# Feed-forward up stage: seven-product columns widened to 3..20, token sums moved to the Vector engine, hand-over to down reordered, filler matmuls after pooling

A Trainium2 kernel in raw Bass, reviewed for correctness before it was run.

## The reference

~~~python
import math
import jax, jax.numpy as jnp
from jax import lax
import numpy as np
D_MODEL = 1024
BATCH = 1
SEQ = 512
DEPTH = 4
N_MIXERS = 3
N_ATTN_LAYERS = (DEPTH + 2) // 3
N_CONV_LAYERS = (DEPTH + 1) // 3
N_POOL_LAYERS = DEPTH // 3
N_HEADS = 8
HEAD_DIM = D_MODEL // N_HEADS // 2
ROT_DIM = HEAD_DIM // 4
ROPE_THETA = 500000.0
Q_BLOCK = 128
LAMBDA_STD = 0.1
CONV_WIDTH = 31
POOL_WINDOWS = (2, 4, 8, 16)
N_POOL_GROUPS = len(POOL_WINDOWS)
POOL_GROUP = D_MODEL // N_POOL_GROUPS
D_FF = int(math.ceil(8 * D_MODEL / 3 / 256) * 256)
ALPHA = float((2 * DEPTH) ** 0.25)
BETA = float((8 * DEPTH) ** -0.25)
LN_EPS = 1e-5
kernel_name = 'hybrid_diffattn_conformer_pool_deepnorm'
def _layer_norm(x, g, b):
    x32 = x.astype(jnp.float32)
    mu = jnp.mean(x32, axis=-1, keepdims=True)
    var = jnp.mean(jnp.square(x32 - mu), axis=-1, keepdims=True)
    y = (x32 - mu) * lax.rsqrt(var + LN_EPS) * g.astype(jnp.float32) + b.astype(jnp.float32)
    return y.astype(x.dtype)
def _rms_norm(x, g):
    x32 = x.astype(jnp.float32)
    y = x32 * lax.rsqrt(jnp.mean(jnp.square(x32), axis=-1, keepdims=True) + LN_EPS) * g.astype(jnp.float32)
    return y.astype(x.dtype)
def _rope_tables(seq, dtype):
    inv_freq = ROPE_THETA ** (-jnp.arange(0, ROT_DIM, 2, dtype=jnp.float32) / ROT_DIM)
    pos = jnp.arange(seq, dtype=jnp.float32)
    ang = pos[:, None] * inv_freq[None, :]
    return jnp.cos(ang).astype(dtype), jnp.sin(ang).astype(dtype)
def _partial_rope(x, cos, sin):
    half = ROT_DIM // 2
    c = cos[None, :, None, None, :]
    s = sin[None, :, None, None, :]
    x1 = x[..., :half]
    x2 = x[..., half:ROT_DIM]
    return jnp.concatenate([x1 * c - x2 * s, x2 * c + x1 * s, x[..., ROT_DIM:]], axis=-1)
def _diff_attention(x, wqkv, wo, lam, subln_g, cos, sin, lambda_init):
    B, S, _ = x.shape
    qkv = x @ wqkv
    q, k, v = jnp.split(qkv, 3, axis=-1)
    q = _partial_rope(q.reshape(B, S, N_HEADS, 2, HEAD_DIM), cos, sin)
    k = _partial_rope(k.reshape(B, S, N_HEADS, 2, HEAD_DIM), cos, sin)
    v = v.reshape(B, S, N_HEADS, 2 * HEAD_DIM)
    lam32 = lam.astype(jnp.float32)
    lam_full = (jnp.exp(jnp.sum(lam32[0] * lam32[1])) - jnp.exp(jnp.sum(lam32[2] * lam32[3]))
                + lambda_init)
    scale = HEAD_DIM ** -0.5
    n_blocks = S // Q_BLOCK
    q_blocks = q.reshape(B, n_blocks, Q_BLOCK, N_HEADS, 2, HEAD_DIM).transpose(1, 0, 2, 3, 4, 5)
    starts = jnp.arange(n_blocks, dtype=jnp.int32) * Q_BLOCK
    k_pos = jnp.arange(S, dtype=jnp.int32)
    def one_block(args):
        q_blk, start = args
        s = jnp.einsum('bqhmd,bkhmd->bhmqk', q_blk, k).astype(jnp.float32) * scale
        q_pos = start + jnp.arange(Q_BLOCK, dtype=jnp.int32)
        causal = k_pos[None, :] <= q_pos[:, None]
        s = jnp.where(causal, s, -1e30)
        p = jax.nn.softmax(s, axis=-1)
        a = p[:, :, 0] - lam_full * p[:, :, 1]
        return jnp.einsum('bhqk,bkhe->bqhe', a.astype(v.dtype), v)
    o = lax.map(one_block, (q_blocks, starts))
    o = o.transpose(1, 0, 2, 3, 4).reshape(B, S, N_HEADS, 2 * HEAD_DIM)
    o = _rms_norm(o, subln_g) * (1.0 - lambda_init)
    return o.reshape(B, S, N_HEADS * 2 * HEAD_DIM) @ wo
def _conformer_conv(x, pw1_w, pw1_b, dw_w, dw_b, ln_g, ln_b, pw2_w, pw2_b):
    h = x @ pw1_w + pw1_b
    a, gate = jnp.split(h, 2, axis=-1)
    h = a * jax.nn.sigmoid(gate)
    h = lax.conv_general_dilated(
        h, dw_w[:, None, :].astype(h.dtype), window_strides=(1,),
        padding=[(CONV_WIDTH - 1, 0)],
        dimension_numbers=('NWC', 'WIO', 'NWC'),
        feature_group_count=D_MODEL) + dw_b
    h = jax.nn.silu(_layer_norm(h, ln_g, ln_b))
    return h @ pw2_w + pw2_b
def _multiscale_pool(x, pool_w, pool_b, pool_scale):
    B, S, D = x.shape
    x32 = x.astype(jnp.float32)
    csum = jnp.concatenate([jnp.zeros((B, 1, D), jnp.float32), jnp.cumsum(x32, axis=1)], axis=1)
    t_idx = jnp.arange(S, dtype=jnp.int32)
    outs = []
    for g, w in enumerate(POOL_WINDOWS):
        cg = csum[..., g * POOL_GROUP:(g + 1) * POOL_GROUP]
        upper = cg[:, 1:]
        lower = jnp.concatenate([jnp.zeros((B, w - 1, POOL_GROUP), jnp.float32),
                                 cg[:, :S - w + 1]], axis=1)
        count = jnp.minimum(t_idx + 1, w).astype(jnp.float32)[None, :, None]
        outs.append((upper - lower) / count)
    pooled = (jnp.concatenate(outs, axis=-1) - x32).astype(x.dtype)
    y = jnp.einsum('bsgc,gcd->bsgd', pooled.reshape(B, S, N_POOL_GROUPS, POOL_GROUP), pool_w)
    return (y.reshape(B, S, D) + pool_b) * pool_scale
def _swiglu(x, w13, w2):
    h = x @ w13
    g, u = jnp.split(h, 2, axis=-1)
    return (jax.nn.silu(g) * u) @ w2
def setup_inputs(seed: int = 0) -> dict:
    key = jax.random.key(seed)
    ks = jax.random.split(key, 24)
    D = D_MODEL
    f32 = jnp.float32
    nrm = lambda k, shape, s: jax.random.normal(k, shape, f32) * s
    return {
        'x': nrm(ks[0], (BATCH, SEQ, D), 1.0),
        'attn_wqkv': nrm(ks[1], (N_ATTN_LAYERS, D, 3 * D), D ** -0.5),
        'attn_wo': nrm(ks[2], (N_ATTN_LAYERS, D, D), BETA * D ** -0.5),
        'attn_lambda': nrm(ks[3], (N_ATTN_LAYERS, 4, HEAD_DIM), LAMBDA_STD),
        'attn_subln_g': 1.0 + nrm(ks[4], (N_ATTN_LAYERS, 2 * HEAD_DIM), 0.02),
        'conv_pw1_w': nrm(ks[5], (N_CONV_LAYERS, D, 2 * D), D ** -0.5),
        'conv_pw1_b': nrm(ks[6], (N_CONV_LAYERS, 2 * D), 0.02),
        'conv_dw_w': nrm(ks[7], (N_CONV_LAYERS, CONV_WIDTH, D), CONV_WIDTH ** -0.5),
        'conv_dw_b': nrm(ks[8], (N_CONV_LAYERS, D), 0.02),
        'conv_ln_g': 1.0 + nrm(ks[9], (N_CONV_LAYERS, D), 0.02),
        'conv_ln_b': nrm(ks[10], (N_CONV_LAYERS, D), 0.02),
        'conv_pw2_w': nrm(ks[11], (N_CONV_LAYERS, D, D), BETA * D ** -0.5),
        'conv_pw2_b': nrm(ks[12], (N_CONV_LAYERS, D), 0.02),
        'pool_w': nrm(ks[13], (N_POOL_LAYERS, N_POOL_GROUPS, POOL_GROUP, POOL_GROUP), BETA * POOL_GROUP ** -0.5),
        'pool_b': nrm(ks[14], (N_POOL_LAYERS, D), 0.02),
        'pool_scale': 1.0 + nrm(ks[15], (N_POOL_LAYERS, D), 0.1),
        'ffn_w13': nrm(ks[16], (DEPTH, D, 2 * D_FF), D ** -0.5),
        'ffn_w2': nrm(ks[17], (DEPTH, D_FF, D), BETA * D_FF ** -0.5),
        'ln1_g': 1.0 + nrm(ks[18], (DEPTH, D), 0.02),
        'ln1_b': nrm(ks[19], (DEPTH, D), 0.02),
        'ln2_g': 1.0 + nrm(ks[20], (DEPTH, D), 0.02),
        'ln2_b': nrm(ks[21], (DEPTH, D), 0.02),
    }
def reference(x, attn_wqkv, attn_wo, attn_lambda, attn_subln_g,
              conv_pw1_w, conv_pw1_b, conv_dw_w, conv_dw_b, conv_ln_g, conv_ln_b,
              conv_pw2_w, conv_pw2_b, pool_w, pool_b, pool_scale,
              ffn_w13, ffn_w2, ln1_g, ln1_b, ln2_g, ln2_b):
    cos, sin = _rope_tables(x.shape[1], x.dtype)
    for i in range(DEPTH):
        mixer, j = i % N_MIXERS, i // N_MIXERS
        if mixer == 0:
            lambda_init = 0.8 - 0.6 * math.exp(-0.3 * i)
            h = _diff_attention(x, attn_wqkv[j], attn_wo[j], attn_lambda[j], attn_subln_g[j],
                                cos, sin, lambda_init)
        elif mixer == 1:
            h = _conformer_conv(x, conv_pw1_w[j], conv_pw1_b[j], conv_dw_w[j], conv_dw_b[j],
                                conv_ln_g[j], conv_ln_b[j], conv_pw2_w[j], conv_pw2_b[j])
        else:
            h = _multiscale_pool(x, pool_w[j], pool_b[j], pool_scale[j])
        x = _layer_norm(ALPHA * x + h, ln1_g[i], ln1_b[i])
        x = _layer_norm(ALPHA * x + _swiglu(x, ffn_w13[i], ffn_w2[i]), ln2_g[i], ln2_b[i])
    return x
_drawn_inputs = setup_inputs
def setup_inputs(seed=0):
    import zlib
    import numpy as np
    out = dict(_drawn_inputs(seed))
    spreads = {}
    factors = {'attn_lambda': 5.94,
     'attn_subln_g': 22.256,
     'conv_pw1_b': 8.0,
     'conv_dw_b': 8.0,
     'conv_ln_g': 24.937,
     'conv_ln_b': 23.495,
     'conv_pw2_b': 4.548,
     'pool_b': 4.57,
     'pool_scale': 3.584}
    for name, (base, spread) in spreads.items():
        noise = np.random.default_rng([zlib.crc32(name.encode()), seed]).standard_normal(out[name].shape)
        drawn = base * np.exp(spread * noise) if base else spread * noise
        out[name] = __import__('jax').numpy.asarray(drawn.astype(out[name].dtype))
    for name, factor in factors.items():
        out[name] = (out[name] * factor).astype(out[name].dtype)
    return out
~~~

## The kernel before

This version passed the check below.

Parts that the change does not touch are left out, as marked.

~~~python
import math
from contextlib import ExitStack
import numpy as np
import concourse.bass as bass
from concourse import mybir
D, SEQ, DEPTH = 1024, 512, 4
P = 128
KD = D // P
TB = SEQ // P
BANK = 512
HEADS, HD = 8, 64
ROT = HD // 4
CONV_W = 31
PAD = CONV_W - 1
WINDOWS = (2, 4, 8, 16)
DFF = int(math.ceil(8 * D / 3 / 256) * 256)
FC = DFF // P
ALPHA = float((2 * DEPTH) ** 0.25)
EPS = 1e-5
RING = 4
LEAD = 2
TAIL = 4
ORDER = (2, 3, 0, 1)
UNIT = 8 * P
IN_ORDER = (0, 1, 2, 3)
PE_TAPS = (10, 10, 10, 10, 10, 10, 10, 10)
DIAGS = 16
FREE_TAPS = 4
SEVEN_FROM, SEVEN_TO = 4, 20
SEVENS = SEVEN_TO - SEVEN_FROM
HALF = SEQ // 2
MIXER = ("attention", "convolution", "pooling")
UNITS = {"attention": (("v", KD), ("qk", 2 * HEADS), ("wo", KD)),
         "convolution": (("pw1", 2 * KD), ("pw2", KD)),
         "pooling": ()}
def lambda_init(i):
    return 0.8 - 0.6 * math.exp(-0.3 * i)
def tap_starts(stream):
    starts = [0]
    for c in range(stream, KD, 2):
        starts.append(starts[-1] + CONV_W - PE_TAPS[c])
    return starts
def order_of(n):
    around_pooling = n // 2 < DEPTH and (MIXER[n // 2 % 3] == "pooling" and n % 2 == 0
                                         or n % 2 == 1 and n // 2 + 1 < DEPTH and MIXER[(n // 2 + 1) % 3] == "pooling")
    return IN_ORDER if around_pooling else ORDER
def to_pooling(b):
    return b % 2 == 0 and 0 < b < 2 * DEPTH and MIXER[b // 2 % 3] == "pooling"
def turned_before(b):
    return sum(TB for k in range(b) if not to_pooling(k))
def first_units():
# ... lines 52 to 57 left out
AHEAD = 2
AHEAD_STAGES = ("v", "pw1", "up")
# ... lines 60 to 85 left out
FORM_NUMBER = {f: n + 1 for n, f in enumerate(form_order())}
FORMS = len(FORM_NUMBER)
G_A1, G_S1, G_S23, G_A22, G_S4 = range(5)
FORM_GROUP = {"A11": G_A1, "A12": G_A1, "S1": G_S1, "S2": G_S23, "S3": G_S23, "A22": G_A22, "S4": G_S4}
FORM_PLACE = {"A11": (0, 0), "A12": (0, 1), "S2": (1, 0), "S3": (1, 1), "A22": (2, 0), "S4": (2, 1), "S1": (3, 0)}
# ... lines 91 to 107 left out
C_IDENT, C_MASK, C_COS, C_SIN = 0, P, 2 * P, 2 * P + SEQ
C_ALL = C_SIN + SEQ
GROUPS = len(WINDOWS)
EDGE = max(WINDOWS)
B_FIRST, B_EDGE = GROUPS * P, 2 * GROUPS * P
B_ALL = B_EDGE + GROUPS * EDGE
def build(nc, x, wqkv, wo, lam, pw1, cln_g, cln_b, pw2, pw2_b, pool_w, pool_b, pool_s, w13, w2, g1, b1, g2, b2,
          columns, constants, bands, out):
    f32, f32r, bf16 = mybir.dt.float32, mybir.dt.float32r, mybir.dt.bfloat16
    ALU, ACT, AX = mybir.AluOpType, mybir.ActivationFunctionType, mybir.AxisListType
# ... lines 118 to 120 left out
    def sb(name, shape, dt=f32):
        return ctx.enter_context(nc.sbuf_tensor(name, shape, dt))
    def sem(name):
        return ctx.enter_context(nc.semaphore(name))
# ... lines 125 to 196 left out
    ps = ctx.enter_context(nc.psum_tensor("ps", [P, 8, BANK], f32))
    T_BANK, S_BANK = 3, 4
# ... lines 199 to 280 left out
    def _(sp):
# ... lines 282 to 310 left out
        def load_up(i):
            u0 = unit0[i, "up"]
            for c in range(FC):
                for h in range(2):
                    u = u0 + 2 * c + h
                    src = by_columns(w13[i], h * DFF + c * P)
                    if SEVEN_FROM <= c - 2 < SEVEN_TO:
                        p = SEVENS * i + c - 2 - SEVEN_FROM
                        sp.wait_ge(form_lo[G_S4], p + 1)
                        sp.wait_ge(form_lo[G_S1], p + 1)
                        sp.dma_start(raw[:, u % RING, :].rearrange("p (k n) -> p k n", n=P), src).then_inc(raw_loaded[u % RING], 16)
                    else:
# ... lines 323 to 354 left out
        for h in range(2):
            sp.wait_ge(x_new, TB * 2 * DEPTH + h)
            sp.dma_start(out[t * P:(t + 1) * P, h * BANK:(h + 1) * BANK], x_nat[:, t, h * BANK:(h + 1) * BANK]).then_inc(stored, 16)
        sp.wait_ge(stored, 16 * (TB + 1))
    @block.gpsimd
    def _(pool):
        nc.gpsimd.memset(neg_half[:, :], -0.5).then_inc(setup_pool, 1)
        pool.wait_ge(raw_loaded[RING - 1], 16)
        pool.dma_start(cols[:, :], columns).then_inc(col_loaded, 16)
# ... lines 364 to 368 left out
        for i in range(DEPTH):
            mixer = MIXER[i % 3]
            for half, (g, b) in enumerate(((g1, b1), (g2, b2))):
# ... lines 372 to 375 left out
                pool.dma_start(ln_gb[:, 1, :], b[i:i + 1, :].to_broadcast([P, D])).then_inc(ln_loaded, 16)
                if half == 1 and i + 1 < DEPTH and MIXER[(i + 1) % 3] == "convolution":
                    j = (i + 1) // 3
                    pool.dma_start(mix_gb[:, 1, :], pw2_b[j:j + 1, :].to_broadcast([P, D])).then_inc(mix_loaded, 16)
                if half == 0 and mixer == "attention":
                    with pool.Fori(0, HEADS) as h:
                        pool.wait_ge(o_ms_done, h + (heads + 1))
                        nc.gpsimd.tensor_tensor(o_rstd[:, :], o_ms[:, :], neg_half[:, :], ALU.pow).then_inc(o_rstd_done, 1)
                    heads += HEADS
                if half == 1:
                    pool.wait_ge(xT_hi_done, turned_before(n + 1))
                    pool.wait_ge(xT_lo_done, turned_before(n + 1))
                    for r, (k0, at) in enumerate(((4, HALF), (0, HALF), (0, 0), (4, 0))):
                        nc.gpsimd.tensor_tensor(t_raw[:, r, :, :], xT_hi[:, k0:k0 + 4, at:at + HALF].bitcast(f32),
                                                xT_lo[:, k0:k0 + 4, at:at + HALF].bitcast(f32), ALU.add).then_inc(t_raw_done, 1)
                    for p in range(SEVENS):
                        m, (ug, uu) = SEVENS * i + p, seven_units(i, p)
                        top, low = raw[:, ug % RING, :], raw[:, uu % RING, :]
                        pool.wait_ge(raw_loaded[uu % RING], loaded(uu))
                        nc.gpsimd.tensor_tensor(low[:, 0:BANK], low[:, 0:BANK], low[:, BANK:2 * BANK], ALU.add).then_inc(form_sum, 1)
                        pool.wait_ge(raw_loaded[ug % RING], loaded(ug))
                        pool.wait_ge(form_sum, 4 * m + 1)
                        if m:
                            pool.wait_ge(form_lo[G_S23], m)
                        nc.gpsimd.tensor_tensor(s23[:, 0, :], low[:, 0:BANK], top[:, 0:BANK], ALU.subtract).then_inc(form_sum, 1)
                        pool.wait_ge(form_sum, 4 * m + 2)
                        nc.gpsimd.tensor_tensor(s23[:, 1, :], low[:, BANK:2 * BANK], s23[:, 0, :], ALU.subtract).then_inc(form_sum, 1)
                        pool.wait_ge(form_lo[G_A1], m + 1)
                        nc.gpsimd.tensor_tensor(top[:, BANK:2 * BANK], top[:, BANK:2 * BANK], s23[:, 0, :], ALU.subtract).then_inc(form_sum, 1)
                if to_pooling(n + 1):
                    j = (i + 1) // 3
                    pool.dma_start(mix_gb[:, 0, :], pool_s[j:j + 1, :].to_broadcast([P, D])).then_inc(mix_loaded, 16)
                    pool.dma_start(mix_gb[:, 1, :], pool_b[j:j + 1, :].to_broadcast([P, D])).then_inc(mix_loaded, 16)
                    pool.wait_ge(form_used, FORMS * (i + 1))
                    for k in range(2):
                        pool.dma_start(pool_wt[:, k, :].rearrange("p (g n) -> p g n", g=GROUPS),
# ... lines 412 to 414 left out
                    pool.wait_ge(mix_loaded, 80)
                    nc.gpsimd.tensor_tensor(mix_gb[:, 1, :], mix_gb[:, 1, :], mix_gb[:, 0, :], ALU.mult).then_inc(pool_step, 1)
                    pool.wait_ge(pool_step, steps + 1)
                    nc.gpsimd.tensor_scalar(mix_gb[:, 1, :], mix_gb[:, 1, :], 1.0 / ALPHA, 1.0, ALU.mult, ALU.mult).then_inc(pool_step, 1)
                    steps += 2
                    pool.wait_ge(pool_step, steps)
                    pool.wait_ge(ln_loaded, 32 * (n + 1))
                    nc.gpsimd.tensor_tensor(ln_gb[:, 1, :], ln_gb[:, 1, :], mix_gb[:, 1, :], ALU.add).then_inc(bias_folded, 1)
                    pool.wait_ge(pool_loaded, 64)
                    for k in range(2):
                        nc.gpsimd.tensor_tensor(pool_wt[:, k, :], pool_wt[:, k, :], mix_gb[:, 0, :], ALU.mult).then_inc(pool_scaled, 1)
                if half == 0 and mixer == "convolution":
                    pool.wait_ge(mix_loaded, 16)
# ... lines 428 to 430 left out
                    for t in ORDER:
                        nc.gpsimd.tensor_scalar(x_nat[:, t, :], x_nat[:, t, :], ALPHA, 1.0, ALU.mult, ALU.mult).then_inc(pool_step, 1)
                        steps += 1
                        pool.wait_ge(pool_step, steps)
                        nc.gpsimd.tensor_tensor(x_nat[:, t, :], x_nat[:, t, :], mix_gb[:, 1, :], ALU.add).then_inc(resid_ready, 1)
                    for s in range(TB):
                        pool.wait_ge(cvar_done, s + 1)
# ... lines 438 to 444 left out
    def _(act):
        def split_w(u, i=None, scale=RING):
            r = u % RING
            step = 0 if i is None else i * scale
            turns = 0 if i is None else i * (16 * (scale // RING))
            act.wait_ge(raw_loaded[r], turns + loaded(u))
            if slot_user_before(u) is not None:
                act.wait_ge(w_used, step + (slot_user_before(u) + 1))
            nc.scalar.activation(weight_hi(u), raw[:, r, :], ACT.Copy).then_inc(w_hi_done, 1)
        def split_a(src, slot):
            nc.scalar.activation(a_hi[:, slot, :], src, ACT.Copy).then_inc(a_hi_done, 1)
        def transposed(b, s):
# ... lines 457 to 461 left out
            else:
                nc.scalar.activation(xT_hi[:, :, t * P:(t + 1) * P], src, ACT.Copy).then_inc(xT_hi_done, 1)
        def up(i, stage, n, func, bias, ahead_of_last=None):
            u0, g0, bank = unit0[i, stage], gated_before(i, stage), up_bank(i, stage)
            which = 0 if stage == "up" else 1
            last_done = (lambda: None)
            def pair(c, it=None):
                for k in range(1 if c == 0 else 0, 2):
                    split_w(u0 + 2 * c + LEAD + k, it)
                step = 0 if it is None else it * RING
                act.wait_ge(w_used, step + (u0 + 2 * c + which + 1))
                if g0 + c >= 2:
                    act.wait_ge(gated, (0 if it is None else it * 2) + (g0 + c - 1))
                kind = dict(bias=bias(c)) if bias else {}
                nc.scalar.activation(gate[:, c % 2, :], ps[:, bank + 2 * (c % 2) + which, :], func, **kind).then_inc(gate_done, 1)
            def activated(c):
                act.wait_ge(w_used, u0 + 2 * c + which + 1)
                act.wait_ge(gated, g0 + c - 1)
                nc.scalar.activation(gate[:, c % 2, :], ps[:, bank + 2 * (c % 2) + which, :], func).then_inc(gate_done, 1)
            def turned_hi(r):
                act.wait_ge(t_sum_done, 4 * i + r + 1)
                nc.scalar.activation(t_hi[:, (T3, T1, T2, T4)[r], :, :], t_raw[:, (T3, T1, T2, T4)[r], :, :], ACT.Copy).then_inc(t_hi_done, 1)
            def form_high(p, g):
                m, (ug, uu) = SEVENS * i + p, seven_units(i, p)
                top, low = raw[:, ug % RING, :], raw[:, uu % RING, :]
                if g == G_A1:
                    act.wait_ge(raw_loaded[ug % RING], loaded(ug))
                    free, src, to = "A12", top, w_hi[:, seven_slot(i, 0), :]
                elif g == G_S1:
                    act.wait_ge(form_sum, 4 * m + 1)
# ... lines 492 to 501 left out
                if p:
                    act.wait_ge(form_used, used(i, p - 1, free))
                else:
                    act.wait_ge(w_used, u0 + 2 * SEVEN_FROM - RING + {"A12": 1, "S3": 2, "A22": 3, "S4": 3, "S1": 4}[free])
                nc.scalar.activation(to, src, ACT.Copy).then_inc(form_hi[g], 1)
            def keep_first(p):
                act.wait_ge(form_used, used(i, p, "A11"))
                if p > 1:
                    act.wait_ge(c21_done, SEVENS * i + p - 1)
                nc.scalar.activation(sums_kept(i)[0][:, p % 2, :], ps[:, seven_bank(i), 0:HALF], ACT.Copy).then_inc(kept, 1)
            def first_tokens(p):
                c = SEVEN_FROM + p
                act.wait_ge(form_used, used(i, p, "A12"))
                act.wait_ge(gated, g0 + c - 1)
                nc.scalar.activation(gate[:, c % 2, 0:HALF], ps[:, seven_bank(i), 0:HALF], func).then_inc(head_done, 1)
            def last_tokens(p):
                c = SEVEN_FROM + p
                act.wait_ge(c12_done, SEVENS * i + p + 1)
                nc.scalar.activation(gate[:, c % 2, HALF:SEQ], gate[:, c % 2, HALF:SEQ], func).then_inc(gate_done, 1)
            if bias is None:
                for c in range(2):
                    pair(c)
                act.wait_ge(w_used, u0 + AHEAD)
                turned_hi(0)
                turned_hi(1)
                split_w(u0 + 2 * SEVEN_FROM - 2)
                turned_hi(2)
                turned_hi(3)
                split_w(u0 + 2 * SEVEN_FROM - 1)
                activated(SEVEN_FROM - 2)
                form_high(0, G_A1)
                form_high(0, G_S23)
                activated(SEVEN_FROM - 1)
                form_high(0, G_A22)
                form_high(0, G_S4)
                form_high(0, G_S1)
                keep_first(0)
                first_tokens(0)
                for p in range(1, SEVENS):
                    form_high(p, G_A1)
                    form_high(p, G_S1)
                    form_high(p, G_S23)
                    keep_first(p)
                    form_high(p, G_A22)
                    form_high(p, G_S4)
                    last_tokens(p - 1)
                    first_tokens(p)
                after = u0 + 2 * SEVEN_TO
                act.wait_ge(form_used, used(i, SEVENS - 1, "A12"))
                split_w(after)
                act.wait_ge(form_used, used(i, SEVENS - 1, "S3"))
                split_w(after + 1)
                act.wait_ge(form_used, used(i, SEVENS - 1, "S4"))
                split_w(after + 2)
                last_tokens(SEVENS - 1)
                act.wait_ge(gated, g0 + SEVEN_TO)
                split_w(after + 3)
                activated(n - 2)
                for c in range(2):
                    act.wait_ge(gated, g0 + c + 1)
                    split_a(hid[:, c * SEQ:(c + 1) * SEQ], c)
                pair(n - 1)
            else:
                for c in range(n - 1):
                    pair(c)
                ahead_of_last()
                pair(n - 1)
        def down(i, stage, n, base, arrived):
            u0 = unit0[i, stage]
            def chunk(c, it=None):
                arrived(c, it)
                if c >= RING:
                    act.wait_ge(w_used, (0 if it is None else it * RING) + (u0 + c - RING + 1))
                src = hid[:, base + c * SEQ:base + (c + 1) * SEQ] if it is None else \
                    hid[:, bass.ds(it * (RING * SEQ) + (base + c * SEQ), SEQ)]
# ... lines 577 to 590 left out
        def blocks(i, half):
# ... lines 592 to 601 left out
            if to_pooling(b):
                act.wait_ge(a_lo_done, chunks_before(i, "down") + FC)
            elif half or MIXER[i % 3] != "pooling":
                for k in range(AHEAD):
# ... lines 606 to 624 left out
        for i in range(DEPTH):
            mixer = MIXER[i % 3]
            if mixer == "attention":
# ... lines 628 to 635 left out
                for t in range(TB):
                    if t < TB - 1:
                        act.wait_ge(v_ready, (TB - 1) * (i // 3) + t + 1)
                    else:
                        act.wait_ge(w_used, unit0[i, "v"] + KD)
                    nc.scalar.activation(v_nat[:, t, :].rearrange("p (b n) -> p b n", b=2), ps[:, 2 * t:2 * t + 2, :],
                                         ACT.Copy).then_inc(v_done, 1)
# ... lines 643 to 768 left out
    def _(dve):
# ... lines 770 to 902 left out
        for i in range(DEPTH):
            mixer = MIXER[i % 3]
            if mixer == "attention":
# ... lines 906 to 913 left out
                PER = 2 * (4 * 2 + 2)
# ... lines 915 to 1020 left out
            elif mixer == "convolution":
# ... lines 1022 to 1026 left out
                def tap(stream, m):
# ... lines 1028 to 1036 left out
                    else:
                        dve.wait_ge(chain_step[stream], m)
                        nc.vector.scalar_tensor_tensor(dws[c], src, cols[:, w:w + 1], dws[c],
                                                       ALU.mult, ALU.add).then_inc(chain_step[stream], 1)
                def glued(c):
                    dve.wait_ge(gate_done, g0 + c + 1)
                    dve.wait_ge(w_used, u0 + 2 * c + 1)
                    b = col["pw1_b", 0] + c
                    at = c * (PAD + SEQ) + PAD
                    nc.vector.scalar_tensor_tensor(hid[:, at:at + SEQ], ps[:, up_bank(i, "pw1") + 2 * (c % 2), :], cols[:, b:b + 1], gate[:, c % 2, :],
                                                   ALU.add, ALU.mult).then_inc(gated, 1)
                ALONE, PACE = 8, 6
                totals = [starts[0][-1], starts[1][-1]]
                x_at, y_at = 0, 0
                for c in range(KD):
                    for k in range(1 if c == 0 else 0, 2):
                        split_w(u0 + 2 * c + LEAD + k)
                    if c == 1:
                        dve.wait_ge(gated, g0 + 1)
                        for m in range(ALONE):
                            tap(0, m)
# ... lines 1058 to 1060 left out
                    if c >= 2:
                        dve.wait_ge(gated, g0 + c)
                        for m in range(PACE):
                            tap(1, y_at + m)
                            tap(0, x_at + m)
                        x_at, y_at = x_at + PACE, y_at + PACE
                    if c < KD - 1:
                        glued(c)
                dve.wait_ge(gated, g0 + KD)
                while y_at < totals[1]:
                    tap(1, y_at)
# ... lines 1072 to 1075 left out
                def centred(s, t):
# ... lines 1077 to 1080 left out
                    link(nc.vector.bn_aggr(mean_var[:, s % 2, :], stats[:, s % 2, :, :].rearrange("p h n -> p (h n)")))
                    nc.vector.tensor_scalar(var_eps[:, s % 2:s % 2 + 1], mean_var[:, s % 2, 1:2], EPS, None, ALU.add).then_inc(cvar_done, 1)
                    if s == 0:
                        dve.wait_ge(mix_loaded, 48)
                    nc.vector.scalar_tensor_tensor(z_nat(t), ps[:, 2 * t:2 * t + 2, :].rearrange("p b n -> p (b n)"),
                                                   mean_var[:, s % 2, 0:1], cln_g_rows, ALU.subtract, ALU.mult).then_inc(ccentred, 1)
                def scaled(s, t):
                    dve.wait_ge(crstd_done, s + 1)
                    dve.wait_ge(ccentred, s + 1)
                    nc.vector.scalar_tensor_tensor(z_nat(t), z_nat(t), rstd[:, s % 2:s % 2 + 1], cln_b_rows,
                                                   ALU.mult, ALU.add).then_inc(cnormed, 1)
                def back_lo(s, t):
                    dve.wait_ge(chi_done, s + 1)
                    src = ps[:, 2 * t:2 * t + 2, :].rearrange("p b (k n) -> p (b k) n", n=P)
                    at = slice(t * P, (t + 1) * P)
                    nc.vector.tensor_tensor(xT_lo[:, :, at], src, xT_hi[:, :, at].bitcast(f32), ALU.subtract).then_inc(clo_done, 1)
                w0 = unit0[i, "pw2"]
                for c in range(LEAD, RING):
# ... lines 1099 to 1111 left out
            bank = up_bank(i, "up")
            def pair(c, it=None):
                for k in range(1 if c == 0 else 0, 2):
                    split_w(u0 + 2 * c + LEAD + k, it)
                dve.wait_ge(gate_done, (0 if it is None else it * 2) + (g0 + c + 1))
                dve.wait_ge(w_used, (0 if it is None else it * RING) + (u0 + 2 * c + 2))
                dst = hid[:, c * SEQ:(c + 1) * SEQ] if it is None else hid[:, bass.ds(it * (2 * SEQ) + c * SEQ, SEQ)]
                nc.vector.tensor_tensor(dst, gate[:, c % 2, :], ps[:, bank + 2 * (c % 2) + 1, :], ALU.mult).then_inc(gated, 1)
            def gating(c):
                dve.wait_ge(gate_done, g0 + c + 1)
                dve.wait_ge(w_used, u0 + 2 * c + 2)
                nc.vector.tensor_tensor(hid[:, c * SEQ:(c + 1) * SEQ], gate[:, c % 2, :], ps[:, bank + 2 * (c % 2) + 1, :], ALU.mult).then_inc(gated, 1)
            def token_sums():
                r22, r12, r11, r21 = (t_raw[:, r, :, :] for r in range(4))
                dve.wait_ge(t_raw_done, 4 * i + 2)
                nc.vector.tensor_tensor(r22, r22, r12, ALU.subtract).then_inc(t_sum_done, 1)
                dve.wait_ge(t_raw_done, 4 * i + 3)
                nc.vector.tensor_tensor(r12, r12, r11, ALU.subtract).then_inc(t_sum_done, 1)
                dve.wait_ge(t_sum_done, 4 * i + 2)
                nc.vector.tensor_tensor(r11, r22, r11, ALU.add).then_inc(t_sum_done, 1)
                dve.wait_ge(t_raw_done, 4 * i + 4)
                dve.wait_ge(t_sum_done, 4 * i + 3)
                nc.vector.tensor_tensor(r21, r21, r11, ALU.subtract).then_inc(t_sum_done, 1)
            def turned_lo(r):
                dve.wait_ge(t_hi_done, 4 * i + r + 1)
                nc.vector.tensor_tensor(t_lo[:, r, :, :], t_raw[:, r, :, :], t_hi[:, r, :, :].bitcast(f32), ALU.subtract).then_inc(t_lo_done, 1)
            def form_low(p, g):
                m, (ug, uu) = SEVENS * i + p, seven_units(i, p)
# ... lines 1140 to 1145 left out
                else:
                    f = {G_S1: "S1", G_A22: "A22", G_S4: "S4"}[g]
                    src = {G_S1: low[:, 0:BANK], G_A22: low[:, BANK:2 * BANK], G_S4: top[:, BANK:2 * BANK]}[g]
                    hi, to = form(w_hi, i, f), form(w_lo, i, f)
                nc.vector.tensor_tensor(to, src, hi.bitcast(f32), ALU.subtract).then_inc(form_lo[g], 1)
            X, Y, Z = seven_bank(i), seven_bank(i) + 1, seven_bank(i) + 2
            firsts, (u2, u3) = sums_kept(i)[0], (sums_kept(i)[1][:, h, :] for h in range(2))
            def make_u2(p):
                dve.wait_ge(kept, SEVENS * i + p + 1)
                dve.wait_ge(form_used, used(i, p, "S2"))
                nc.vector.tensor_tensor(u2, firsts[:, p % 2, :], ps[:, Y, 0:HALF], ALU.add).then_inc(u2_done, 1)
            def make_u3_c22(p):
                c = SEVEN_FROM + p
                dve.wait_ge(form_used, used(i, p, "S3"))
                nc.vector.tensor_tensor(u3, firsts[:, p % 2, :], ps[:, Y, 0:HALF], ALU.add).then_inc(u3_done, 1)
                dve.wait_ge(u3_done, SEVENS * i + p + 1)
                nc.vector.tensor_tensor(hid[:, c * SEQ + HALF:(c + 1) * SEQ], u3, ps[:, Z, 0:HALF], ALU.add).then_inc(c22_done, 1)
            def make_c21(p):
                c = SEVEN_FROM + p
                dve.wait_ge(form_used, used(i, p, "A22"))
                nc.vector.tensor_tensor(hid[:, c * SEQ:c * SEQ + HALF], firsts[:, p % 2, :], ps[:, Y, 0:HALF], ALU.add).then_inc(c21_done, 1)
            def make_c12(p):
                c = SEVEN_FROM + p
                dve.wait_ge(form_used, used(i, p, "S4"))
                dve.wait_ge(u2_done, SEVENS * i + p + 1)
                nc.vector.tensor_tensor(gate[:, c % 2, HALF:SEQ], u2, ps[:, Z, 0:HALF], ALU.add).then_inc(c12_done, 1)
            def gating_seven(p):
                c = SEVEN_FROM + p
                dve.wait_ge(gate_done, g0 + c + 1)
                dve.wait_ge(c21_done, SEVENS * i + p + 1)
                dve.wait_ge(c22_done, SEVENS * i + p + 1)
                both = hid[:, c * SEQ:(c + 1) * SEQ]
                nc.vector.tensor_tensor(both, gate[:, c % 2, :], both, ALU.mult).then_inc(gated, 1)
            pair(0)
            split_w(u0 + 4)
            split_w(u0 + 5)
            token_sums()
            gating(1)
            split_w(u0 + 6)
            split_w(u0 + 7)
            for r in range(4):
                turned_lo(r)
            form_low(0, G_A1)
            gating(2)
            form_low(0, G_S23)
            form_low(0, G_A22)
            form_low(0, G_S4)
            gating(3)
            form_low(0, G_S1)
            make_u2(0)
            for p in range(1, SEVENS):
                form_low(p, G_A1)
                make_u3_c22(p - 1)
                form_low(p, G_S1)
                form_low(p, G_S23)
                make_c21(p - 1)
                form_low(p, G_A22)
                make_c12(p - 1)
                form_low(p, G_S4)
                gating_seven(p - 1)
                make_u2(p)
            after, last = u0 + 2 * SEVEN_TO, SEVENS - 1
            split_w(after)
            make_u3_c22(last)
            split_w(after + 1)
            make_c21(last)
            make_c12(last)
            split_w(after + 2)
            gating_seven(last)
            split_w(after + 3)
            gating(FC - 2)
            for c in range(2):
                split_a(hid[:, c * SEQ:(c + 1) * SEQ], c, chunks_before(i, "down") + c + 1)
            pair(FC - 1)
            down(i, "down", FC, 0)
            blocks(i, 1, unit0[i, "down"] + FC - 1)
    @block.tensor
    def _(pe):
        def exact(dst, lhs, rhs, start, stop, check=False):
            nc.tensor.matmul(dst, lhs[0], rhs[0], start=start, stop=False, skip_group_check=check)
            nc.tensor.matmul(dst, lhs[0], rhs[1], start=False, stop=False, skip_group_check=check)
            return nc.tensor.matmul(dst, lhs[1], rhs[0], start=False, stop=stop, skip_group_check=check)
        def split_ready(u, it=None):
            step = 0 if it is None else it * RING
            pe.wait_ge(w_hi_done, step + (u + 1))
            pe.wait_ge(w_lo_done, step + (u + 1))
        def up_unit(u, bank, it=None, part=None):
            if not part:
                split_ready(u, it)
# ... lines 1235 to 1238 left out
            if part in (None, 3):
                m.then_inc(w_used, 1)
        def up_columns(u, bank, at):
            split_ready(u)
            for k in range(KD):
# ... lines 1244 to 1246 left out
        def up(i, stage, n):
            u0, g0, bank = unit0[i, stage], gated_before(i, stage), up_bank(i, stage)
            b = 2 * i + (stage == "up")
            def pair(c, it=None):
                if g0 + c >= 2:
                    pe.wait_ge(gated, (0 if it is None else it * 2) + (g0 + c - 1))
                for s in range(2):
                    up_unit(u0 + 2 * c + s, bank + 2 * (c % 2) + s, it)
            turned(b)
            for k in range(AHEAD + 1):
                up_columns(u0 + k, bank + k, second_half(b)).then_inc(w_used, 1)
            up_unit(u0 + AHEAD + 1, bank + AHEAD + 1)
            X, Y, Z = seven_bank(i), seven_bank(i) + 1, seven_bank(i) + 2
# ... lines 1260 to 1265 left out
            def product(p, f):
                m, g = SEVENS * i + p, FORM_GROUP[f]
                pe.wait_ge(form_hi[g], m + 1)
                pe.wait_ge(form_lo[g], m + 1)
                if f == "A11" and p:
                    pe.wait_ge(head_done, m)
# ... lines 1272 to 1287 left out
                for k in range(4):
# ... lines 1289 to 1293 left out
                    if k == 0 and (p, f) == (SEVENS - 1, "A11"):
                        for m, done in zip(ms, (w_hi_done, w_lo_done, w_used)):
                            m.then_inc(done, 2 * SEVENS)
                ms[-1].then_inc(form_used, 1)
            if stage == "up":
                for c in range(2, SEVEN_FROM):
# ... lines 1300 to 1303 left out
                c = SEVEN_TO
                pe.wait_ge(gated, g0 + c - 1)
                up_unit(u0 + 2 * c, bank + 2 * (c % 2))
                for p, f in order[-2:]:
# ... lines 1308 to 1347 left out
        def turned(b):
            pe.wait_ge(xT_hi_done, turned_before(b + 1))
            pe.wait_ge(xT_lo_done, turned_before(b + 1))
        def v_block(u0, c, t):
            return down_block((xT_hi[:, c, :], xT_lo[:, c, :]), u0 + c, t, c == 0, c == KD - 1)
        def ahead(b, k):
            if k == 0:
                pe.wait_ge(xT_hi_done, turned_before(b) + 2)
                pe.wait_ge(xT_lo_done, turned_before(b) + 2)
            i, stage = b // 2, "up" if b % 2 else UNITS[MIXER[b // 2 % 3]][0][0]
            u0 = unit0[i, stage]
# ... lines 1359 to 1370 left out
        def down(i, stage, n, bank_free):
# ... lines 1372 to 1375 left out
            def chunk(c, it=None):
                chunk_ready(a0 + c + 1, it)
                split_ready(u0 + c, it)
                for s, t in enumerate(first_banks):
                    if c == 0 and s == 2:
                        bank_free()
                    m = down_block(acts(c), u0 + c, t, c == 0, False)
                m.then_inc(w_used, 1)
            body = n - TAIL
            k = body % RING if body % RING else RING
# ... lines 1386 to 1392 left out
        def down_end(i, stage, n):
# ... lines 1394 to 1400 left out
            for s, t in enumerate(order_of(b - 1)):
                if b == 2 * DEPTH and s == TB - 1:
                    for h in range(2):
                        at = slice(h * BANK, (h + 1) * BANK)
                        for c in range(body, n):
                            lhs = [a[:, t * P:(t + 1) * P] for a in acts(c)]
                            m = exact(ps[:, 2 * t + h, :], lhs, (weight_hi(u0 + c)[:, at], weight_lo(u0 + c)[:, at]), False, c == n - 1)
                            if h:
                                m.then_inc(w_used, 1)
                        if h == 0:
                            m.then_inc(y_ready, 1)
                    continue
                for c in range(body, n):
                    if s == 0:
                        chunk_ready(a0 + c + 1)
                        split_ready(u0 + c)
                    m = down_block(acts(c), u0 + c, t, False, c == n - 1)
                    if s == TB - 1:
                        m.then_inc(w_used, 1)
                if s < TB - 1:
                    m.then_inc(y_ready, 1)
                if s and to_pooling(b):
                    pool_turn(b, s - 1)
                elif s in (1, 2) and b < 2 * DEPTH:
                    turn(b, s - 1)
            if b < 2 * DEPTH and not to_pooling(b):
                turns_end(b)
        def idle_products(n):
            for _ in range(n):
                nc.tensor.matmul(ps[:, 3, :], zeros[:, 0:P], zeros[:, 0:BANK], start=True, stop=True)
        pe.wait_ge(zeroed, 1)
        idle_products(8)
        pe.wait_ge(ident_loaded, 16)
        turn(0, 0)
        turn(0, 1)
        idle_products(8)
        turns_end(0)
        heads = 0
        for i in range(DEPTH):
            mixer = MIXER[i % 3]
            if mixer == "attention":
                u0, H0 = unit0[i, "qk"], heads
                v0 = unit0[i, "v"]
                turned(2 * i)
                for c in range(AHEAD + 1):
                    for t in order_of(2 * i - 1)[2:]:
                        m = v_block(v0, c, t)
                    m.then_inc(w_used, 1)
                for c in range(AHEAD + 1, KD):
                    split_ready(v0 + c)
                    for t in range(TB):
                        m = v_block(v0, c, t)
                        if c == KD - 1 and t < TB - 1:
                            m.then_inc(v_ready, 1)
                    m.then_inc(w_used, 1)
                pe.wait_ge(v_done, TB * (i // 3) + 1)
                def at(it, n, base):
# ... lines 1458 to 1598 left out
            elif mixer == "convolution":
# ... lines 1600 to 1627 left out
                for n in range(FREE_TAPS):
                    pe.wait_ge(diag_done, n + 1)
                    for t in range(TB // 2):
                        tap(n, t)
                pe.wait_ge(gated, g0 + KD)
                for n in range(FREE_TAPS):
                    for t in range(TB // 2, TB):
# ... lines 1635 to 1652 left out
                def first_units_of(s):
# ... lines 1654 to 1656 left out
                    for c in range(RING):
# ... lines 1658 to 1660 left out
                        if s == TB - 1:
                            m.then_inc(w_used, 1)
                def later_units(s):
                    t = ORDER[s]
                    for c in range(RING, KD):
# ... lines 1666 to 1668 left out
                        if s == TB - 1:
                            m.then_inc(w_used, 1)
                    if s < TB - 1:
                        m.then_inc(y_ready, 1)
# ... lines 1673 to 1687 left out
            else:
# ... lines 1689 to 1694 left out
                            m = nc.tensor.matmul(ps[:, 2 * t + g // 2, half:half + 2 * P], pT[:, 2 * g + part, t * P:(t + 1) * P],
                                                 pool_wt[:, part, g * 2 * P:(g + 1) * 2 * P],
                                                 start=g % 2 == 0 and part == 0, stop=g % 2 == 1 and part == 1)
                    m.then_inc(y_ready if t < TB - 1 else pw_done, 1)
                pe.wait_ge(pool_scaled, 2)
                pooled_out(0)
                pool_turn(b - 1, TB - 1)
                pooled_out(1)
                pooled_out(2)
                turn(b, 0)
                pooled_out(3)
                turn(b, 1)
                turns_end(b)
            up(i, "up", FC)
            g0 = gated_before(i, "up")
            down(i, "down", FC, lambda: pe.wait_ge(gated, g0 + FC))
    ctx.close()
def constants_of_the_shapes():
    c = np.zeros((P, C_ALL), np.float32)
    c[:, C_IDENT:C_IDENT + P] = np.eye(P)
    c[:, C_MASK:C_MASK + P] = np.where(np.arange(P)[None, :] > np.arange(P)[:, None], -1e30, 0.0)
    half = ROT // 2
    inv_freq = np.float32(500000.0) ** (-np.arange(0, ROT, 2, dtype=np.float32) / np.float32(ROT))
    angle = np.arange(SEQ, dtype=np.float32)[None, :] * inv_freq.astype(np.float32)[:, None]
    c[:, C_COS:C_COS + SEQ] = 1.0
# ... lines 1720 to 1734 left out
def kernel(**inputs):
# ... lines 1736 to 1760 left out
    for name, v in send.items():
        arrays[f"in_{name}"] = np.ascontiguousarray(v)
        aps[name] = nc.dram_tensor(f"in_{name}", v.shape, mybir.dt.from_np(v.dtype), kind="ExternalInput").ap()
    out = nc.dram_tensor("out", (SEQ, D), mybir.dt.float32, kind="ExternalOutput").ap()
# ... lines 1765 to 1768 left out
~~~

## The change

The change runs 18 instead of 16 of the 22 feed-forward column chunks through the seven-product scheme, leaving columns 0 to 2 and 21 on the plain path. The whole-token sums that feed the token forms move from GpSimd to VectorE, so GpSimd can begin the weight sums sooner. The tail is rearranged so that the first two down units and activation chunks are split while the last plain column is computed. Fourteen matmuls on a re-zeroed buffer keep TensorE busy in the pooling layer while the last transposes wait.

~~~diff
--- before.py
+++ after.py
@@ -25,9 +25,9 @@
 IN_ORDER = (0, 1, 2, 3)
 PE_TAPS = (10, 10, 10, 10, 10, 10, 10, 10)
 DIAGS = 16
 FREE_TAPS = 4
-SEVEN_FROM, SEVEN_TO = 4, 20
+SEVEN_FROM, SEVEN_TO = 3, 21
 SEVENS = SEVEN_TO - SEVEN_FROM
 HALF = SEQ // 2
 MIXER = ("attention", "convolution", "pooling")
 UNITS = {"attention": (("v", KD), ("qk", 2 * HEADS), ("wo", KD)),
@@ -384,11 +384,8 @@
                     heads += HEADS
                 if half == 1:
                     pool.wait_ge(xT_hi_done, turned_before(n + 1))
                     pool.wait_ge(xT_lo_done, turned_before(n + 1))
-                    for r, (k0, at) in enumerate(((4, HALF), (0, HALF), (0, 0), (4, 0))):
-                        nc.gpsimd.tensor_tensor(t_raw[:, r, :, :], xT_hi[:, k0:k0 + 4, at:at + HALF].bitcast(f32),
-                                                xT_lo[:, k0:k0 + 4, at:at + HALF].bitcast(f32), ALU.add).then_inc(t_raw_done, 1)
                     for p in range(SEVENS):
                         m, (ug, uu) = SEVENS * i + p, seven_units(i, p)
                         top, low = raw[:, ug % RING, :], raw[:, uu % RING, :]
                         pool.wait_ge(raw_loaded[uu % RING], loaded(uu))
@@ -475,9 +472,10 @@
                 kind = dict(bias=bias(c)) if bias else {}
                 nc.scalar.activation(gate[:, c % 2, :], ps[:, bank + 2 * (c % 2) + which, :], func, **kind).then_inc(gate_done, 1)
             def activated(c):
                 act.wait_ge(w_used, u0 + 2 * c + which + 1)
-                act.wait_ge(gated, g0 + c - 1)
+                if g0 + c >= 2:
+                    act.wait_ge(gated, g0 + c - 1)
                 nc.scalar.activation(gate[:, c % 2, :], ps[:, bank + 2 * (c % 2) + which, :], func).then_inc(gate_done, 1)
             def turned_hi(r):
                 act.wait_ge(t_sum_done, 4 * i + r + 1)
                 nc.scalar.activation(t_hi[:, (T3, T1, T2, T4)[r], :, :], t_raw[:, (T3, T1, T2, T4)[r], :, :], ACT.Copy).then_inc(t_hi_done, 1)
@@ -518,18 +516,14 @@
                 c = SEVEN_FROM + p
                 act.wait_ge(c12_done, SEVENS * i + p + 1)
                 nc.scalar.activation(gate[:, c % 2, HALF:SEQ], gate[:, c % 2, HALF:SEQ], func).then_inc(gate_done, 1)
             if bias is None:
-                for c in range(2):
-                    pair(c)
-                act.wait_ge(w_used, u0 + AHEAD)
-                turned_hi(0)
-                turned_hi(1)
-                split_w(u0 + 2 * SEVEN_FROM - 2)
-                turned_hi(2)
-                turned_hi(3)
-                split_w(u0 + 2 * SEVEN_FROM - 1)
-                activated(SEVEN_FROM - 2)
+                for k in range(AHEAD + 1, 2 * SEVEN_FROM):
+                    split_w(u0 + k)
+                activated(0)
+                activated(1)
+                for r in range(4):
+                    turned_hi(r)
                 form_high(0, G_A1)
                 form_high(0, G_S23)
                 activated(SEVEN_FROM - 1)
                 form_high(0, G_A22)
@@ -545,23 +539,22 @@
                     form_high(p, G_A22)
                     form_high(p, G_S4)
                     last_tokens(p - 1)
                     first_tokens(p)
-                after = u0 + 2 * SEVEN_TO
-                act.wait_ge(form_used, used(i, SEVENS - 1, "A12"))
+                after, last = u0 + 2 * SEVEN_TO, SEVENS - 1
+                act.wait_ge(form_used, used(i, last, "A12"))
                 split_w(after)
-                act.wait_ge(form_used, used(i, SEVENS - 1, "S3"))
+                act.wait_ge(form_used, used(i, last, "S3"))
                 split_w(after + 1)
-                act.wait_ge(form_used, used(i, SEVENS - 1, "S4"))
-                split_w(after + 2)
-                last_tokens(SEVENS - 1)
-                act.wait_ge(gated, g0 + SEVEN_TO)
-                split_w(after + 3)
-                activated(n - 2)
+                last_tokens(last)
+                act.wait_ge(form_used, used(i, last, "S4"))
                 for c in range(2):
                     act.wait_ge(gated, g0 + c + 1)
                     split_a(hid[:, c * SEQ:(c + 1) * SEQ], c)
-                pair(n - 1)
+                    if c:
+                        act.wait_ge(gated, g0 + SEVEN_TO)
+                    split_w(after + 2 + c)
+                activated(n - 1)
             else:
                 for c in range(n - 1):
                     pair(c)
                 ahead_of_last()
@@ -1120,8 +1113,15 @@
             def gating(c):
                 dve.wait_ge(gate_done, g0 + c + 1)
                 dve.wait_ge(w_used, u0 + 2 * c + 2)
                 nc.vector.tensor_tensor(hid[:, c * SEQ:(c + 1) * SEQ], gate[:, c % 2, :], ps[:, bank + 2 * (c % 2) + 1, :], ALU.mult).then_inc(gated, 1)
+            def tokens_whole():
+                turns = turned_before(2 * i + 2)
+                dve.wait_ge(xT_hi_done, turns)
+                dve.wait_ge(xT_lo_done, turns)
+                for r, (k0, at) in enumerate(((4, HALF), (0, HALF), (0, 0), (4, 0))):
+                    nc.vector.tensor_tensor(t_raw[:, r, :, :], xT_hi[:, k0:k0 + 4, at:at + HALF].bitcast(f32),
+                                            xT_lo[:, k0:k0 + 4, at:at + HALF].bitcast(f32), ALU.add).then_inc(t_raw_done, 1)
             def token_sums():
                 r22, r12, r11, r21 = (t_raw[:, r, :, :] for r in range(4))
                 dve.wait_ge(t_raw_done, 4 * i + 2)
                 nc.vector.tensor_tensor(r22, r22, r12, ALU.subtract).then_inc(t_sum_done, 1)
@@ -1175,23 +1175,22 @@
                 dve.wait_ge(c21_done, SEVENS * i + p + 1)
                 dve.wait_ge(c22_done, SEVENS * i + p + 1)
                 both = hid[:, c * SEQ:(c + 1) * SEQ]
                 nc.vector.tensor_tensor(both, gate[:, c % 2, :], both, ALU.mult).then_inc(gated, 1)
-            pair(0)
-            split_w(u0 + 4)
-            split_w(u0 + 5)
+            for k in range(AHEAD + 1, 2 * SEVEN_FROM - 1):
+                split_w(u0 + k)
+            tokens_whole()
+            gating(0)
             token_sums()
-            gating(1)
-            split_w(u0 + 6)
-            split_w(u0 + 7)
+            split_w(u0 + 2 * SEVEN_FROM - 1)
             for r in range(4):
                 turned_lo(r)
             form_low(0, G_A1)
-            gating(2)
+            gating(SEVEN_FROM - 2)
             form_low(0, G_S23)
             form_low(0, G_A22)
             form_low(0, G_S4)
-            gating(3)
+            gating(SEVEN_FROM - 1)
             form_low(0, G_S1)
             make_u2(0)
             for p in range(1, SEVENS):
                 form_low(p, G_A1)
@@ -1207,17 +1206,18 @@
             after, last = u0 + 2 * SEVEN_TO, SEVENS - 1
             split_w(after)
             make_u3_c22(last)
             split_w(after + 1)
+            if to_pooling(2 * i + 2):
+                dve.wait_ge(form_lo[G_S23], SEVENS * (i + 1))
+                nc.vector.memset(zeros[:, :], 0.0).then_inc(zeroed, 1)
             make_c21(last)
             make_c12(last)
-            split_w(after + 2)
             gating_seven(last)
-            split_w(after + 3)
-            gating(FC - 2)
             for c in range(2):
                 split_a(hid[:, c * SEQ:(c + 1) * SEQ], c, chunks_before(i, "down") + c + 1)
-            pair(FC - 1)
+                split_w(after + 2 + c)
+            gating(FC - 1)
             down(i, "down", FC, 0)
             blocks(i, 1, unit0[i, "down"] + FC - 1)
     @block.tensor
     def _(pe):
@@ -1424,11 +1424,11 @@
                 elif s in (1, 2) and b < 2 * DEPTH:
                     turn(b, s - 1)
             if b < 2 * DEPTH and not to_pooling(b):
                 turns_end(b)
-        def idle_products(n):
+        def idle_products(n, bank=3):
             for _ in range(n):
-                nc.tensor.matmul(ps[:, 3, :], zeros[:, 0:P], zeros[:, 0:BANK], start=True, stop=True)
+                nc.tensor.matmul(ps[:, bank, :], zeros[:, 0:P], zeros[:, 0:BANK], start=True, stop=True)
         pe.wait_ge(zeroed, 1)
         idle_products(8)
         pe.wait_ge(ident_loaded, 16)
         turn(0, 0)
@@ -1703,8 +1703,11 @@
                 pooled_out(2)
                 turn(b, 0)
                 pooled_out(3)
                 turn(b, 1)
+                pe.wait_ge(zeroed, 2)
+                pe.wait_ge(xT_lo_done, turned_before(b) + 1)
+                idle_products(14, 0)
                 turns_end(b)
             up(i, "up", FC)
             g0 = gated_before(i, "up")
             down(i, "down", FC, lambda: pe.wait_ge(gated, g0 + FC))
~~~

## The check

The check is the build for the chip, then a run in the instruction-level simulator with its race detector on. The run must end, and the outputs must be finite and agree with the reference within bounds. The ways it can end:

A. it passes
B. a data race: two accesses to the same memory (SBUF, PSUM or DRAM) that nothing orders, a PSUM bank conflict among them
C. a semaphore race: a wait that different increments can meet, or an increment or clear that is not ordered with a wait and can change what the wait sees
D. deadlock or hang: instructions wait on each other for ever, whether the build finds the cycle, the simulator stops, or the run times out
E. NaN or inf turns up in an output or on the way
F. wrong values: finite, but they differ from the reference by more than the check allows
G. a read of memory that was never written or still holds another tile's data, or an access out of bounds
H. the build refuses the kernel: no space, an operand or instruction that the hardware rules do not allow, or a check of the builder such as low-precision accumulation
I. the chip stops the program with an error

## The review, before the run

Constants: DFF = 2816, so FC = 22. SEVENS = 18, with plain columns 0, 1, 2 and 21. Let u0 be the first up unit; down then starts at u0+44.

**Start of up.** Units u0..u0+2 are already split. ACT splits u0+3..u0+5, and DVE splits u0+3, u0+4 and later u0+5. The count before the sevens is u0+6. The p = 0 waits, `u0 + 2 * SEVEN_FROM - RING + {...}`, become u0+3 to u0+6, which match the slots of units u0+2..u0+5. This assumes `seven_slot` follows 2*SEVEN_FROM. No cycle: of ACT's activations `gating(0)` needs only `activated(0)`, `token_sums` follows it, and `turned_hi` follows that. `activated(1)` waits for w_used u0+3, which covers the removed wait for u0+AHEAD.

**t_raw.** DVE waits for the same xT counts that GpSimd used. Increments stay at four per layer, and `token_sums` still waits on `t_raw_done`. Safe.

**gate and gated.** Columns 0, 1, 2, then 18 sevens, then 21 give 22 increments each of `gate_done` and `gated`. The new guard in `activated` covers a first layer with g0 = 0.

**w slots at the tail.** 36 is a multiple of RING, so after+k lands on form slot k. A12, S3 and S4 are awaited before slots 0, 1 and 2 are rewritten. Slot 3, whose spare half appears to hold the kept sums, waits for `gated, g0 + SEVEN_TO`. DVE reaches its slot 3 write after `gating_seven(last)`, which depends on c12, c21 and c22. Safe.

**PSUM.** Down chunk 0 needs the a_lo increment that follows `gating_seven(last)`, so X, Y and Z have been read. Column 21's banks are protected by `bank_free` at gated g0+22.

**Filler.** `zeroed` reaches 2 only in layer 1. The memset follows form_lo S23 and, in DVE order, form_low S4, which should already depend on GpSimd's last read of s23. Bank 0 is free once xT_lo_done reaches turned_before(5)+1 = 17. GpSimd's next s23 write waits for all of xT, which comes after the filler on PE. Safe.

**raw ring, the least trusted place.** Column c reuses the raw slots of column c-2. `load_up` has a special wait for this: `if SEVEN_FROM <= c - 2 < SEVEN_TO`, then form_lo of S4 and S1. It covers loads up to column 21, whose predecessor is column 19.

Column 20 is now also a seven. Its two raw slots are next taken by down units u0+44 and u0+45, which `load_up` does not load. The change adds no wait on the sync queue.

The ordinary reuse rule is presumably w_hi_done/w_lo_done of u-RING+1, that is u0+41 and u0+42. Those counters no longer mean that raw was read. PE adds the whole amount at once on the last A11: `m.then_inc(done, 2 * SEVENS)`. They jump from u0+6 to u0+42 there, so both waits pass.

At that moment only form A1 of p = 17 is known to be finished. GpSimd's `top[:, BANK:2 * BANK]` subtraction and the ACT and DVE reads for S1, A22 and S4 may still be pending on the same slots. The sync queue has passed only the p = 16 form waits, so it can start the DMA into `raw` at once.

Before the change the jump ended at u0+40. Units u0+40 and u0+41 were split normally and raised the counts honestly, so the same rule was sound. A fix would make the first two down loads wait for form_lo[G_S4] and form_lo[G_S1] at SEVENS * (i + 1).

The down loader is not shown, so an existing stricter wait could save it. The special case sits inside `load_up`, which argues against that. Overwritten weights would also give wrong values, but the race detector should speak first.

Numerics: two more columns by the same scheme should add little error. The moved sums are the same fp32 adds.

A 0.22, B 0.63, C 0.03, D 0.04, E 0.01, F 0.04, G 0.01, H 0.02, I 0.00

Forecast: B

## The result

The version failed with a data race.

~~~text
RaceCondition: Single-core race (core 0)
WRITE(raw) without proper synchronization with prior op READ(raw) which is Pool instruction #103, but this WRITE is only synchronized with Pool instructions through #101. The current op is SDMA packets on HWDGE queue of SP (qSPDynamicHW) engines 0,1,2,3,4,5,6,7,8,9,10,11,12,13,14,15 (#82 on engine 0).
Prior Instruction I-1507 :  PL TensorTensor wait:S[form_lo2]>=17 out=[dt.float32@s23_set:[[1024, 128], [1, 512]]] in=[dt.float32@raw_set+1024:[[4096, 128], [1, 512]], dt.float32@raw_set:[[4096, 128], [1, 512]]] op=AluOpType.subtract  update:S[form_sum]++1
Current Instruction I-333 :  SP DMACopy wait:S[w_lo_done]>=73 out=[dt.float32@raw_set:[[4096, 128], [1, 1024]]] in=[dt.float32@in_w2_set:[[1024, 128], [1, 1024]]] queue=qSPDynamicHW mode=Copy oob_is_err=True cce_op=AluOpType.bypass single_packet=False ant_dge_precooked=True  update:S[raw_loaded0]+=16
~~~

## The repair

A later version passed the same check. Against the failing version:

~~~diff
--- before.py
+++ after.py
@@ -341,18 +341,20 @@
             if mixer == "attention":
                 for c in range(0 if i else RING, KD):
                     load_v(i, c)
                 load_pairs(wqkv[j], unit0[i, "qk"], HEADS, 0, D)
                 load_rows(wo[j], unit0[i, "wo"], KD)
             elif mixer == "convolution":
                 load_pairs(pw1[j], unit0[i, "pw1"], KD, 0, D)
                 load_rows(pw2[j], unit0[i, "pw2"], KD)
             load_up(i)
+            sp.wait_ge(form_lo[G_S4], SEVENS * (i + 1))
+            sp.wait_ge(form_lo[G_S1], SEVENS * (i + 1))
             load_rows(w2[i], unit0[i, "down"], FC)
         for s, t in enumerate(order_of(2 * DEPTH - 1)[:TB - 1]):
             sp.wait_ge(x_new, TB * (2 * DEPTH - 1) + s + 1)
             sp.dma_start(out[t * P:(t + 1) * P, :], x_nat[:, t, :]).then_inc(stored, 16)
         t = order_of(2 * DEPTH - 1)[TB - 1]
         for h in range(2):
             sp.wait_ge(x_new, TB * 2 * DEPTH + h)
             sp.dma_start(out[t * P:(t + 1) * P, h * BANK:(h + 1) * BANK], x_nat[:, t, h * BANK:(h + 1) * BANK]).then_inc(stored, 16)
         sp.wait_ge(stored, 16 * (TB + 1))
~~~

## Why

The cause is `SEVEN_FROM, SEVEN_TO = 3, 21`, together with a loader on the sync queue that was left as it was. Column 20 becomes a seven-product column, and no wait guards the release of its raw slots to the down stage.

In layer 0 the attention stages take 8 + 16 + 8 = 32 units, so up starts at unit u0 = 32. Up has 44 units, so down starts at unit 76. With RING = 4, unit 76 uses raw slot 0. Column 20 (p = 17) has units 72 and 73, so its `top` is slot 0 and its `low` is slot 1.

The tool shows the DMA from `in_w2` into slot 0 waiting on `S[w_lo_done]>=73`. That is 76 - 4 + 1, the ordinary reuse rule: unit 72 has been split.

Unit 72 is no longer split. The seven-product columns are accounted for in one step, on the k = 0 matmuls of the last A11: `m.then_inc(done, 2 * SEVENS)`. The counters stand at u0 + 6 = 38 before it and 74 after it, so the waits for 73 and 74 both pass at that moment.

In the printed lines, the forms of p = 17 that A11 waits for are the high and low parts of group A1; its other printed wait, `head_done`, concerns p = 16. On VectorE `form_low(p, G_A1)` comes before the S1, S23, A22 and S4 forms of the same p. The jump therefore says nothing about those.

The prior instruction waits on `S[form_lo2]>=17`. That is `pool.wait_ge(form_lo[G_S23], m)` with m = 17. It is the subtraction into `s23[:, 0, :]` that reads `low[:, 0:BANK]` (slot 1) and `top[:, 0:BANK]` (slot 0). Nothing orders the slot 0 DMA after it.

The sync queue's last form waits are in `load_up`. For c = 21 they use p = 16 and wait for 17. They reach Pool's last sum of p = 16, which is two Pool instructions before the reported one in the printed loop. This fits "only synchronized with Pool instructions through #101" against #103.

Before the change the jump ended at u0 + 40. Units u0 + 40 and u0 + 41 were split normally, so counts u0 + 41 and u0 + 42 did mean that their raw slots had been read.

The repair adds two waits on the sync queue between `load_up(i)` and `load_rows(w2[i], ...)`: `form_lo[G_S4]` and `form_lo[G_S1]` at `SEVENS * (i + 1)`. The S4 low part reads `top[:, BANK:2 * BANK]`, which Pool's fourth sum of that p rewrites. Pool's two reads into s23 come before that sum. In the loop over p, S4 is also the last form on both ACT and VectorE, so the raw data behind the earlier forms have been read by then.

The repair is a cure. It waits for the real last readers and does not merely satisfy the checker. The S1 wait looks redundant for p = 17, since `form_low(p, G_S1)` precedes S4 there; it repeats the pair used in `load_up`.

The repair changes nothing else. The move of the token sums to VectorE, the guard in `activated`, the reordered tail, the zeros memset and the filler matmuls all stay in the version that passed.

The run stops at its first race, so it does not show whether the DMA into slot 1 (wait 74) would also have been reported; by the same arithmetic it is unordered too. Whether the S4 wait alone is enough was not run. The cost of the waits is not shown.

## On a chip

Yes, it could do harm: by the code, nothing holds the DMA of down weights back until GpSimd, ScalarE and VectorE have finished reading column 20's raw slots, and the architecture page of the Trainium skill calls unsynchronised access to the same memory a real hazard. The result could be silently wrong weight forms in that column, or wrong down weights if GpSimd's fourth sum writes into `top` after the DMA has landed there. Whether the DMA would actually win depends on timing that no run shows.

## The review in hindsight

The review was right in letter and cause. The deciding step was to ask which loads next take column 20's slots and what the counters mean at that point: "They jump from u0+6 to u0+42 there, so both waits pass." The presumed rule "w_hi_done/w_lo_done of u-RING+1, that is u0+41 and u0+42" is borne out by the tool's wait, since u0 + 41 = 73 in layer 0.

One detail differs. The review gave Pool's pending access as the `top[:, BANK:2 * BANK]` subtraction. The tool met an earlier one, the read of `top[:, 0:BANK]` for `s23[:, 0, :]`. Both lie in the same unguarded stretch, so the conclusion is unaffected. The proposed fix, waits on S4 and S1 at `SEVENS * (i + 1)`, is what the repair adds, placed before all the down loads.

## What to carry to other kernels

When a loop range grows, find who reuses the buffers of the new last trip, even if that code belongs to the next stage and is untouched by the diff. Check that each guard tied to the range (here `if SEVEN_FROM <= c - 2 < SEVEN_TO` inside `load_up`) still covers every reuse. Where a counter is advanced in bulk by another engine, as `then_inc(done, 2 * SEVENS)` does, a value inside the jump does not by itself prove that a buffer was read; list each wait whose threshold falls inside the jump, its end included, and find what else orders it.
